# A change to a kernel

A Trainium2 kernel in raw Bass for eight cores. Each change is traced through the code before it is run; then its result is given, and at the end why.

## The inputs

From the reference program:

~~~python
D_MODEL = 1024
BATCH = 1
SEQ = 1024
DEPTH = 1
HEAD_DIM = 64
N_Q_HEADS = 8
N_KV_HEADS = 2
Q_PER_KV = N_Q_HEADS // N_KV_HEADS
ATTN_WIDTH = N_Q_HEADS * HEAD_DIM
KV_WIDTH = N_KV_HEADS * HEAD_DIM
WINDOW = 128
BLOCK = 128
N_BUCKETS = 32
MAX_DISTANCE = 128
CONV_WIDTH = D_MODEL - ATTN_WIDTH
CONV_GROUPS = 8
CONV_K = 3
IN_PROJ_WIDTH = ATTN_WIDTH + 2 * KV_WIDTH + 3 * CONV_WIDTH
D_FF = -(-8 * D_MODEL // (3 * 256)) * 256
N_MOD = 6
EPS = 1e-6
NEG_INF = -1e30
kernel_name = "hymba_swa_sink_shortconv_adaln_block"
_drawn_inputs = setup_inputs
def setup_inputs(seed: int = 0) -> dict:
    key = jax.random.key(seed)
    ks = jax.random.split(key, 20)
    f32 = jnp.float32
    n = lambda k, shape, scale: (jax.random.normal(k, shape, f32) * scale)
    return {
        "x": n(ks[0], (BATCH, SEQ, D_MODEL), 1.0),
        "c": n(ks[1], (BATCH, D_MODEL), 1.0),
        "rel_bias": n(ks[2], (N_BUCKETS, N_Q_HEADS), 0.5),
        "w_ada": n(ks[3], (DEPTH, D_MODEL, N_MOD * D_MODEL), D_MODEL ** -0.5),
        "b_ada": n(ks[4], (DEPTH, N_MOD * D_MODEL), 0.01),
        "g_norm1": 1.0 + n(ks[5], (DEPTH, D_MODEL), 0.02),
        "w_in": n(ks[6], (DEPTH, D_MODEL, IN_PROJ_WIDTH), D_MODEL ** -0.5),
        "sinks": n(ks[7], (DEPTH, N_Q_HEADS), 1.0),
        "conv_w": n(ks[8], (DEPTH, CONV_K, CONV_WIDTH), CONV_K ** -0.5),
        "g_attn_out": 1.0 + n(ks[9], (DEPTH, ATTN_WIDTH), 0.02),
        "g_conv_out": 1.0 + n(ks[10], (DEPTH, CONV_WIDTH), 0.02),
        "w_out": n(ks[11], (DEPTH, D_MODEL, D_MODEL), D_MODEL ** -0.5),
        "g_norm2": 1.0 + n(ks[12], (DEPTH, D_MODEL), 0.02),
        "w_gu": n(ks[13], (DEPTH, D_MODEL, 2 * D_FF), D_MODEL ** -0.5),
        "w_down": n(ks[14], (DEPTH, D_FF, D_MODEL), D_FF ** -0.5),
        "g_final": 1.0 + n(ks[15], (D_MODEL,), 0.02),
    }
def setup_inputs(seed=0):
    import zlib
    import numpy as np
    out = dict(_drawn_inputs(seed))
    spreads = {}
    factors = {'b_ada': 3.245,
     'g_norm1': 3.761,
     'sinks': 29.827,
     'g_attn_out': 69.672,
     'g_conv_out': 68.246,
     'g_norm2': 14.32,
     'g_final': 21.585}
    for name, (base, spread) in spreads.items():
        noise = np.random.default_rng([zlib.crc32(name.encode()), seed]).standard_normal(out[name].shape)
        drawn = base * np.exp(spread * noise) if base else spread * noise
        out[name] = __import__('jax').numpy.asarray(drawn.astype(out[name].dtype))
    for name, factor in factors.items():
        out[name] = (out[name] * factor).astype(out[name].dtype)
    return out
~~~

## The kernel

This version passes the check below. Parts that the changes do not touch are left out, as marked.

~~~python
from contextlib import ExitStack
import concourse.bass as bass
from concourse import mybir
CORES = 8
P = 128
SEQ = 1024
D = 1024
HEAD = 64
HQ = 8
HKV = 2
G = HQ // HKV
ATTN = HQ * HEAD
KVW = HKV * HEAD
CONV = D - ATTN
# ... lines 15 to 21 left out
MASKED = -1e30
KC = D // P
HALF = 512
CC = CONV // P
AC = ATTN // P
# ... lines 27 to 32 stand in the diff
V_GATTN = 3 * KC
V_GCONV = V_GATTN + AC
V_TAPS = V_GCONV + CC
V_BIAS = V_TAPS + TAPS * CC
V_SINK = V_BIAS + 4 * KC
V_SHIFT_BIAS, V_SCALE_BIAS = V_BIAS, V_BIAS + 2 * KC
V_THERE = V_SINK + HQ
V_COLS = V_THERE + 2
SLOTS = 6
SLOT = KC * HALF
GATE_AFTER = (5, 8)
# ... lines 44 to 52 stand in the diff
N_CHUNKS = len(ORDER)
AT = {chunk: n for n, chunk in enumerate(ORDER)}
C_KV, C_Q = AT["kv",], AT["q",]
C_CONV = [AT["conv", n] for n in range(3)]
C_WO = [AT["wo", half] for half in range(2)]
WD_CHUNKS = [(half, first, (2,) * ((min(KC, FC - first)) // 2)) for half in range(2) for first in range(0, FC, KC)]
WD_CHUNKS[-1] = (*WD_CHUNKS[-1][:2], (2, 2, 1, 1))
PARTS = [1] * N_CHUNKS
for _chunk, _parts in (*((("mod", i), MOD_BLOCKS) for i in range(2 * PAIRS)),
                       (("gu", 0), 4), (("gu", 1), 2), (("gu", FG - 2), 2), (("gu", FG - 1), 2)):
    PARTS[AT[_chunk]] = _parts
for _n, (_, _, _tiles) in enumerate(WD_CHUNKS):
    PARTS[AT["wd", _n]] = len(_tiles)
PT = 2
PG = KC // PT
PLAIN = 2
PIECES = [(AT["gu", n], q * PARTS[AT["gu", n]] // PG, PT * q, PT) for n in range(FG) for q in range(PG)]
DOWN_FIRST = len(PIECES)
DOWN_PIECES = []
# ... lines 72 to 81 left out
X2_SUMS = 6
# ... lines 83 to 88 left out
def hymba_block(nc, xs, cols, rowvecs, bias_tables, w_mod, w_gate, w_kv, w_q,
                w_conv, w_out, w_gu, w_down, out):
    ctx = ExitStack()
    with ctx:
        def sb(name, shape, dt=F32, stack=ctx):
            return stack.enter_context(nc.sbuf_tensor(name, shape, dt))
# ... lines 95 to 97 left out
        x2 = sb("x2", [P, 2, D])
# ... lines 99 to 101 left out
        row = sb("row", [P, 3, D])
        col = sb("col", [P, V_COLS])
        ident = sb("ident", [P, P])
        ones = sb("ones", [P, P])
        condz = sb("condz", [P, KC, 32])
        mod = sb("mod", [P, 2, 2, KC])
        sumsq = sb("sumsq", [P, 9])
        mean4 = sb("mean4", [P, 3])
        inv = sb("inv", [P, 6])
# ... lines 111 to 119 left out
        x1 = sb("x1", [P, D])
# ... lines 121 to 123 left out
        with ExitStack() as fa:
            xT = sb("xT", [P, KC, TOK], F32, fa)
            hT = sb("hT", [P, KC, TOK], F32, fa)
            bias = sb("bias", [P, HQ, TOK], F32, fa)
            with ExitStack() as fx:
                xn = sb("xn", [P, 2, D], F32, fx)
            s = sb("s", [P, HKV, G, TOK], F32, fa)
            pT = sb("pT", [P, HKV, 2, G, P], F32, fa)
            qT = sb("qT", [P, AC, P], F32, fa)
            kz = sb("kz", [P, HKV, TOK], F32, fa)
            vtok = sb("vtok", [P, 2, KVW], F32, fa)
            gate_c = sb("gate_c", [P, 2, TC], F32, fa)
            u = sb("u", [P, 2, TC], F32, fa)
            y = sb("y", [P, 2, P], F32, fa)
            conv = sb("conv", [P, CC, P], F32, fa)
# ... lines 139 to 144 stand in the diff
            act = sb("act", [P, 2, FC, P], F32R, fb)
            act_last = sb("act_last", [P, PLAIN, P], F32, fb)
            hid = sb("hid", [P, 2, 2 * P], F32, fb)
        x2g = x1n
        def flat(ap):
            return ap.rearrange("p a b -> p (a b)")
        stage = ring[:, SLOTS - 1, :]
# ... lines 152 to 173 stand in the diff
        loaded = [[sem(f"loaded{b}_{part}") for part in range(4)] for b in range(SLOTS)]
        def slot(n):
            return ring[:, n % SLOTS, :]
        def mod_block(i, b):
            return slot(AT["mod", i])[:, b * D:(b + 1) * D]
        def wait_loaded(engine, n, part=0):
# ... lines 180 to 183 left out
        def _(sp):
            def load(n, src, width, part=0, at=0):
                sp.dma_start(slot(n)[:, at:at + width], src).then_inc(loaded[n % SLOTS][part], 16)
            def block_of(src, at, width, tiles):
                return bass.AP(tensor=src.tensor, offset=src.offset + at * P * width, ap=[[tiles * width, P], [1, tiles * width]])
# ... lines 189 to 195 stand in the diff
                    kind, *which = ORDER[m]
                    if kind == "kv":
                        sp.wait_ge(S["kv_done"], 1)
                    elif kind == "q":
                        sp.wait_ge(S["q_done"], 1)
                    elif kind == "conv":
                        sp.wait_ge(S["conv_done"], (4 * which[0] + 3) // 3 + 1)
                    elif kind == "wo":
                        sp.wait_ge(S["out_done"], which[0] + 1)
                    elif kind == "mod":
# ... lines 206 to 220 stand in the diff
                elif kind == "wd":
                    half, first, tiles = WD_CHUNKS[which[0]]
                    at = 0
                    for part, w in enumerate(tiles):
                        load(n, block_of(w_down, half * FC + first + at, HALF, w), w * HALF, part, at * HALF)
                        at += w
                    continue
                elif kind in ("kv", "q"):
                    src = {"kv": w_kv, "q": w_q}[kind]
                else:
                    src = {"mod": w_mod, "conv": w_conv, "wo": w_out, "gu": w_gu}[kind][which[0]]
                width = src.shape[1] // PARTS[n]
                for part in range(PARTS[n]):
                    load(n, block_of(src, part, width, 1), width, part, part * width)
            for half in range(2):
                sp.wait_ge(S[("y_made", "y_made_v")[half]], 1)
                sp.dma_start(out[:, half * HALF:(half + 1) * HALF], x2g[:, half * HALF:(half + 1) * HALF]).then_inc(S["stored"], 16)
            sp.wait_ge(S["stored"], 32)
        @block.gpsimd
        def _(pool):
            pool.memset(ones[:], 1.0)
            pool.memset(ident[:], 0.0)
            pool.memset(mean4[:, 0:1], 4 * EPS)
            pool.drain()
            pool.affine_select(out=ident[:], in_=ident[:], compare_op=ALU.not_equal, fill=1.0, base=0,
# ... lines 246 to 252 stand in the diff
                pool.affine_select(out=bias[:, :, 0:P], in_=bias[:, :, 0:P], compare_op=ALU.is_ge, fill=MASKED, base=1 - P,
                                   pattern=[[0, HQ], [1, P]], channel_multiplier=1).then_inc(S["bias_masked"], 1)
            mask_bias()
            c_ = X2_PARTS[0]
            pool.wait_ge(S["x2_scaled"], 1)
            pool.tensor_tensor(x2g[:, c_], x2g[:, c_], x1[:, c_], ALU.add).then_inc(S["x2_begun"], 1)
            pool.wait_ge(S["x2_squared"], 1)
            pool.tensor_tensor(x2g[:, c_], x2g[:, c_], row[:, 2, c_], ALU.mult).then_inc(S["x2_gained"], 1)
        @block.scalar
        def _(a):
# ... lines 263 to 275 stand in the diff
                             accum_out=sumsq[:, t:t + 1]).then_inc(S["x_summed"], 1)
            a.drain()
            a.wait_ge(S["const_made"], 1)
            for t in range(2):
# ... lines 280 to 285 stand in the diff
                             ACT.Copy).then_inc(S["xT_copied"], 1)
# ... lines 287 to 300 stand in the diff
                r = slice(kv * HEAD, (kv + 1) * HEAD)
                a.activation(kz[r, kv, :], ps[r, B_KV, 0:TOK], ACT.Copy)
            a.activation(vtok[:].rearrange("p t n -> p (t n)"), ps[:, B_KV, TOK:2 * TOK], ACT.Copy).then_inc(S["kv_copied"], 1)
            a.wait_ge(S["q_done"], 1)
            a.activation(qT[:].rearrange("p j n -> p (j n)"), ps[:, B_Q, :], ACT.Copy).then_inc(S["q_copied"], 1)
            def exps(kv):
                a.wait_ge(S["max_ready"], kv + 1)
                for g in range(G):
                    a.activation(s[:, kv, g, :], s[:, kv, g, :], ACT.Exp, bias=negmax[:, kv, g:g + 1],
                                 accum_out=psums[:, kv, g:g + 1])
                a.activation(esink[:, kv, :], sinkarg[:, kv, :], ACT.Exp).then_inc(S["probs_ready"], 1)
            def normalise(kv):
                a.wait_ge(S["den_ready"], kv + 1)
                for g in range(G):
                    ins = a.activation(s[:, kv, g, :], s[:, kv, g, :], ACT.Copy, scale=rden[:, kv, g:g + 1])
                ins.then_inc(S["probs_normed"], 1)
            def copy_c(i):
                a.wait_ge(S["conv_done"], i + 1)
                if i >= 2:
                    a.wait_ge(S["conv_made"], i - 1)
                a.activation(gate_c[:, i % 2, :], ps[:, B_CONV[i % 2], 0:TC], ACT.Copy).then_inc(S["c_copied"], 1)
            def copy_pT(kv):
                a.wait_ge(S["probs_turned"], kv + 1)
                b = B_PROBS[kv]
                a.activation(pT[:, kv].rearrange("p c g q -> p (c g q)"), ps[:, b:b + 2, :].rearrange("p c n -> p (c n)"),
                             ACT.Copy).then_inc(S["pT_copied"], 1)
# ... lines 327 to 333 stand in the diff
            normalise(0)
            normalise(1)
            copy_c(0)
            copy_c(1)
            square_conv(0)
            copy_pT(0)
            copy_pT(1)
            square_conv(1)
# ... lines 342 to 358 stand in the diff
                a.wait_ge(S["x1_made"], half + 1)
                a.activation(x1T[:, 4 * half:4 * half + 4, :].rearrange("p k n -> p (k n)"), x1[:, half * HALF:(half + 1) * HALF], ACT.Square,
# ... lines 361 to 367 stand in the diff
                a.activation(x1n[:, c_], x1[:, c_], ACT.Copy, scale=inv[:, 2:3]).then_inc(S["x1_scaled"], 1)
            for half in range(2):
                a.wait_ge(S["x1_turned"], half + 1)
                a.activation(flat(x1T[:, 4 * half:4 * half + 4, :]), ps[:, B_X1T + half, :], ACT.Copy).then_inc(S["x1T_copied"], 1)
            a.drain()
            def high_h2(g):
                a.wait_ge(S["mod_made"], PAIRS + g + 1)
                for k in (2 * g, 2 * g + 1):
                    ins = a.activation(h2[:, 0, k, :], x1T[:, k, :], ACT.Identity, scale=mod[:, 1, 1, k:k + 1], bias=mod[:, 1, 0, k:k + 1])
                ins.then_inc(S["h2_hi"], 1)
            def high(p):
                chunk, part, first, tiles = PIECES[p]
# ... lines 380 to 382 left out
                a.activation(whi[:, p % HIGHS, 0:tiles, :].rearrange("p k n -> p (k n)"),
                             slot(chunk)[:, first * HALF:(first + tiles) * HALF], ACT.Copy).then_inc(S["w_hi"], 1)
            def silu(n):
                a.wait_ge(S["piece_done"], PG * (n + 1))
                if n >= 2:
                    a.wait_ge(S["hid_turned"], n - 1)
                a.activation(hid[:, n % 2, :], ps[:, B_GU[n % 2], 0:2 * P], ACT.Silu).then_inc(S["silu_done"], 1)
            def act_high(n):
# ... lines 391 to 402 stand in the diff
                    if n >= 1:
                        high(PG * n + q)
                if n >= 1:
                    silu(n - 1)
                if n >= 2:
                    act_high(n - 2)
                if n - 2 in GATE_AFTER:
                    half = GATE_AFTER.index(n - 2)
                    make_gate(1, half, B_G2[half])
# ... lines 412 to 418 left out
            a.activation(act_last[:].rearrange("p k n -> p (k n)"), ps[:, B_HID[(FG - 1) % 2], 0:2 * P], ACT.Copy).then_inc(S["act_copied"], 1)
            act_high(FG - 1)
            def square_x2(n):
# ... lines 422 to 425 left out
                c_ = X2_PARTS[n]
                a.activation(flat(ps[:, B_GU[0]:B_GU[1] + 1, :])[:, c_], x2g[:, c_], ACT.Square,
                             accum_out=sumsq[:, X2_SUMS + n:X2_SUMS + n + 1]).then_inc(S["x2_squared"], 1)
            for p in range(DOWN_FIRST + 4, len(PIECES)):
                high(p)
            a.activation(root[:, 5:6], mean4[:, 0:1], ACT.Sqrt)
            square_x2(0)
            square_x2(1)
# ... lines 434 to 440 stand in the diff
        @block.vector
        def _(v):
            def inv_sqrt(n, dst, src, width, part, done=None):
                m4, g, w = (nwt[:, i:i + 1] for i in range(3))
                v.tensor_scalar(m4, src, -4.0 / width, part, ALU.mult, ALU.subtract)
                v.wait_ge(S["rooted"], n + 1)
                v.reciprocal(g, root[:, n:n + 1])
                v.drain()
                v.scalar_tensor_tensor(w, g, m4, g, ALU.mult, ALU.mult)
                v.drain()
                ins = v.scalar_tensor_tensor(dst, w, 3.0, g, ALU.add, ALU.mult)
                if done is not None:
                    ins.then_inc(done, 1)
# ... lines 454 to 462 stand in the diff
                v.tensor_scalar(xn[:, t, :], x2[:, t, :], inv[:, t:t + 1], None, ALU.mult).then_inc(S["x_scaled"], 1)
            def take_row(j):
                sub, half = divmod(j, 2)
                if j >= 2:
                    v.wait_ge(S["gate_summed"], j - 1)
                v.wait_ge(S["gate_multiplied"], j + 1)
                v.tensor_tensor(arow[:, j % 2, :], ps[:, B_MULT[j], :], row[:, sub, half * HALF:(half + 1) * HALF], ALU.add).then_inc(S["gate_row"], 1)
            def dot(i, b):
                wait_loaded(v, AT["mod", i], b)
                w = mod_block(i, b)
                v.scalar_tensor_tensor(w, w, 1.0, condb[:], ALU.mult, ALU.mult, accum_out=raw[:, i, b:b + 1]).then_inc(S["mod_dotted"], 1)
            def finish_pair(sub, pair):
                i = sub * PAIRS + pair
                v.drain()
# ... lines 477 to 481 left out
                v.tensor_tensor(mod[:, sub, 0, 2 * pair:2 * pair + 2], raw[:, i, 1::2], col[:, b:b + 2], ALU.add).then_inc(S["mod_made"], 1)
            def make_pair(sub, pair, first=0):
                for b in range(first, MOD_BLOCKS):
                    dot(sub * PAIRS + pair, b)
                finish_pair(sub, pair)
            v.wait_ge(S["cols_loaded"], 16)
            v.tensor_scalar(col[:, V_SCALE_BIAS:V_SCALE_BIAS + 2 * KC], col[:, V_SCALE_BIAS:V_SCALE_BIAS + 2 * KC], 1.0, None, ALU.add)
            v.wait_ge(S["condb_made"], 1)
# ... lines 490 to 492 left out
            v.wait_ge(S["bias_masked"], 1)
            v.tensor_scalar(bias[:, :, P:TOK], bias[:, :, P:TOK], col[:, V_THERE + 1:V_THERE + 2], None, ALU.add)
            v.drain()
            def softmax(kv):
                heads = slice(kv * G, (kv + 1) * G)
                b = B_SCORES[kv]
                v.wait_ge(S["scores_done"], kv + 1)
                v.scalar_tensor_tensor(s[:, kv], ps[:, b:b + 2, :].rearrange("p b (g k) -> p (b g) k", g=2), HEAD ** -0.5,
                                       bias[:, heads, ::-1], ALU.mult, ALU.add).then_inc(S["scores_read"], 1)
                v.drain()
                v.tensor_reduce(top[:, kv, :], s[:, kv], AX.X, ALU.max)
                v.drain()
                v.scalar_tensor_tensor(negmax[:, kv, :], top[:, kv, :], -1.0, nsink[:, heads], ALU.mult, ALU.min)
                v.drain()
                v.tensor_tensor(sinkarg[:, kv, :], negmax[:, kv, :], col[:, V_SINK + kv * G:V_SINK + (kv + 1) * G],
                                ALU.add).then_inc(S["max_ready"], 1)
            def denominators(kv):
                v.wait_ge(S["probs_ready"], kv + 1)
                v.tensor_tensor(rden[:, kv, :], psums[:, kv, :], esink[:, kv, :], ALU.add)
                v.drain()
                v.reciprocal(rden[:, kv, :], rden[:, kv, :]).then_inc(S["den_ready"], 1)
            def gated_conv(i):
                bank, uu, yy = ps[:, B_CONV[i % 2], :], u[:, i % 2, :], y[:, i % 2, :]
                v.wait_ge(S["c_copied"], i + 1)
                v.tensor_tensor(uu, bank[:, TC:2 * TC], gate_c[:, i % 2, :], ALU.mult)
                v.drain()
                v.tensor_scalar(uu[:, 0:HALO], uu[:, 0:HALO], col[:, V_THERE:V_THERE + 1], None, ALU.mult)
                v.drain()
                tap = V_TAPS + i
                v.tensor_scalar(yy, uu[:, 0:P], col[:, tap:tap + 1], None, ALU.mult)
                for j in range(1, TAPS):
                    v.drain()
                    v.scalar_tensor_tensor(yy, uu[:, j:j + P], col[:, tap + j * CC:tap + j * CC + 1], yy, ALU.mult, ALU.add)
                v.drain()
                v.tensor_tensor(conv[:, i, :], bank[:, 2 * TC:2 * TC + P], yy, ALU.mult).then_inc(S["conv_made"], 1)
            softmax(0)
            softmax(1)
            denominators(0)
            denominators(1)
            gated_conv(0)
# ... lines 533 to 563 stand in the diff
                v.wait_ge(S["x1T_copied"], g // 2 + 1)
                for k in (2 * g, 2 * g + 1):
                    v.tensor_scalar(h2_full[:, k, :], x1T[:, k, :], mod[:, 1, 1, k:k + 1], mod[:, 1, 0, k:k + 1], ALU.mult, ALU.add)
                v.drain()
            def low_h2(g):
                v.wait_ge(S["h2_hi"], g + 1)
                k = slice(2 * g, 2 * g + 2)
                v.tensor_tensor(h2[:, 1, k, :], h2_full[:, k, :], h2[:, 0, k, :], ALU.subtract).then_inc(S["h2_lo"], 1)
            def low(p):
                chunk, part, first, tiles = PIECES[p]
                v.wait_ge(S["w_hi"], p + 1)
                if p >= LOWS:
                    v.wait_ge(S["piece_done"], p - LOWS + 1)
# ... lines 577 to 587 stand in the diff
            full_h2(3)
            low_h2(3)
            def hidden(n):
                v.wait_ge(S["silu_done"], n + 1)
                v.tensor_tensor(hid[:, n % 2, :], ps[:, B_GU[n % 2], 2 * P:4 * P], hid[:, n % 2, :], ALU.mult).then_inc(S["hid_made"], 1)
            def act_low(n):
                v.wait_ge(S["act_hi"], n + 1)
                v.tensor_tensor(act[:, 1, 2 * n:2 * n + 2, :].rearrange("p k n -> p (k n)"), ps[:, B_HID[n % 2], 0:2 * P],
                                act[:, 0, 2 * n:2 * n + 2, :].rearrange("p k n -> p (k n)"), ALU.subtract).then_inc(S["act_lo"], 1)
# ... lines 597 to 611 left out
            def scale_x2(n):
                c_ = X2_PARTS[n]
# ... lines 614 to 619 left out
            def add_x1(n):
                c_ = X2_PARTS[n]
                v.tensor_tensor(x2g[:, c_], x2g[:, c_], x1[:, c_], ALU.add).then_inc(S["x2_made"], 1)
# ... lines 623 to 627 left out
            v.drain()
            add_x1(1)
            add_x1(2)
            v.wait_ge(S["x2_squared"], 1)
            v.tensor_scalar(mean4[:, 2:3], sumsq[:, X2_SUMS:X2_SUMS + 1], 4.0 / D, 4 * EPS, ALU.mult, ALU.add)
            v.drain()
            v.wait_ge(S["x2_squared"], 2)
# ... lines 635 to 641 stand in the diff
            pe.wait_ge(S["const_made"], 1)
            pe.wait_ge(S["c_loaded"], 16)
# ... lines 644 to 651 stand in the diff
                wait_loaded(pe, chunk)
                for k in range(KC):
                    g = k % 4
                    ins = pe.matmul(ps[32 * g:32 * g + 32, B_MULT[j], :], condz[:, k, :], w[:, k, :], start=k < 4, stop=k >= 4)
                ins.then_inc(S["gate_multiplied"], 1)
            def sum_gate(j, bank):
                pe.wait_ge(S["gate_row"], j + 1)
                pe.matmul(ps[:, bank, :], ones[:], arow[:, j % 2, :], start=True, stop=True).then_inc(S["gate_summed"], 1)
            for t in range(2):
                pe.wait_ge(S["x_scaled"], t + 1)
# ... lines 662 to 672 stand in the diff
            wait_loaded(pe, C_KV)
            for k in range(KC):
                pe.wait_ge(S["h_made"], k + 1)
                ends = dict(stop=k == KC - 1, skip_group_check=True)
                pe.matmul(ps[:, B_KV, 0:TOK], kv[:, 0, k, :], hT[:, k, :], start=k == 0, **ends)
                for t in range(2):
                    ins = pe.matmul(ps[:, B_KV, TOK + t * KVW:TOK + (t + 1) * KVW], hT[:, k, t * P:(t + 1) * P], kv[:, 1, k, :], start=False, **ends)
                if k == 0:
                    wait_loaded(pe, C_Q)
                if k == KC - 1:
                    ins.then_inc(S["kv_done"], 1)
                for j in range(AC):
                    ins = pe.matmul(ps[:, B_Q, j * P:(j + 1) * P], wq[:, j, k, :], hT[:, k, P:TOK], start=k == 0 and j == 0, **ends)
            ins.then_inc(S["q_done"], 1)
            def conv_tile(i):
                if i >= 2:
                    pe.wait_ge(S["conv_made"], i - 1)
                for m in range(3):
                    tile = 3 * i + m
                    chunk = C_CONV[tile // 4]
                    wait_loaded(pe, chunk)
                    w = slot(chunk).rearrange("p (t k n) -> p t k n", t=4, k=KC)
                    width = P if m == 2 else TC
                    for k in range(KC):
                        ins = pe.matmul(ps[:, B_CONV[i % 2], m * TC:m * TC + width], w[:, tile % 4, k, :], hT[:, k, TOK - width:TOK],
                                        start=k == 0, stop=k == KC - 1)
                ins.then_inc(S["conv_done"], 1)
            def turn_probs(kv_):
                pe.wait_ge(S["probs_normed"], kv_ + 1)
                for c_ in range(2):
                    for g in range(G):
                        ins = pe.transpose(ps[:, B_PROBS[kv_] + c_, g * P:(g + 1) * P], s[:, kv_, g, c_ * P:(c_ + 1) * P], ident[:])
                ins.then_inc(S["probs_turned"], 1)
            def pv(kv_):
                pe.wait_ge(S["pT_copied"], kv_ + 1)
                for c_ in range(2):
                    ins = pe.matmul(ps[kv_ * HEAD:(kv_ + 1) * HEAD, B_ATTN, :], vtok[:, c_, kv_ * HEAD:(kv_ + 1) * HEAD],
                                    pT[:, kv_, c_].rearrange("p g q -> p (g q)"), start=c_ == 0, stop=c_ == 1)
                ins.then_inc(S["pv_done"], 1)
# ... lines 712 to 719 stand in the diff
                ins.then_inc(S["scores_done"], 1)
            conv_tile(0)
            conv_tile(1)
            turn_probs(0)
            pe.wait_ge(S["scores_read"], 2)
            turn_probs(1)
# ... lines 726 to 758 stand in the diff
                ins = pe.transpose(ps[:, B_X1T + k // 4, (k % 4) * P:(k % 4 + 1) * P], x1n[:, k * P:(k + 1) * P], ident[:])
                if k % 4 == 3:
                    ins.then_inc(S["x1_turned"], 1)
            def high_products(p, bank, lhs, first_tile, tiles, start):
                pe.wait_ge(S["w_hi"], p + 1)
                for q in range(tiles):
                    for m in range(2):
                        pe.matmul(ps[:, bank, :], lhs[:, m, first_tile + q, :], whi[:, p % HIGHS, q, :], start=start and q == 0 and m == 0, stop=False)
            def low_products(p, bank, lhs, first_tile, tiles, stop):
                pe.wait_ge(S["w_lo"], p + 1)
                for q in range(tiles):
                    ins = pe.matmul(ps[:, bank, :], lhs[:, 0, first_tile + q, :], wlo[:, p % LOWS, q, :], start=False, stop=stop and q == tiles - 1)
# ... lines 771 to 778 left out
            for n in range(FG):
                if n >= 2:
                    pe.wait_ge(S["hid_made"], n - 1)
                for q in range(PG + 1):
                    if n == 0 and q < PG:
                        pe.wait_ge(S["h2_lo"], q + 1)
# ... lines 785 to 795 left out
            def low_down(n):
                half, first, tiles = DOWN_PIECES[n]
                low_products(DOWN_FIRST + n, B_DOWN[half], act, first, tiles, half == 0 and first + tiles == FC)
            for n, (half, first, tiles) in enumerate(DOWN_PIECES):
                if n == 1:
                    turn_hidden(FG - 1)
                if half == 0:
                    pe.wait_ge(S["act_lo"], (first + tiles) // 2)
# ... lines 804 to 808 left out
            for q in range(PLAIN):
                wait_loaded(pe, N_CHUNKS - 1, PARTS[N_CHUNKS - 1] - PLAIN + q)
                at = (FC - PLAIN - WD_CHUNKS[-1][1] + q) * HALF
# ... lines 812 to 824 left out
def kernel(x, c, rel_bias, w_ada, b_ada, g_norm1, w_in, sinks, conv_w, g_attn_out, g_conv_out, w_out,
# ... lines 826 to 853 left out
    for half, first, widths in WD_CHUNKS:
# ... lines 855 to 857 left out
    cols = np.concatenate(
# ... lines 859 to 876 left out
    for core in range(CORES):
        there = core > 0
        own = {
            "xs": np.ascontiguousarray(blocks[core:core + 2].transpose(1, 0, 2)),
            "cols": np.concatenate([cols, np.tile(np.array([[float(there), 0.0 if there else MASKED]], np.float32), (P, 1))], axis=1),
# ... lines 882 to 891 left out
~~~

## The check

Each version is built for the chip and then run in the instruction-level simulator with its race detector on. The run must end, and the outputs must be finite and agree with the reference within bounds. A version can fail by a data race, a semaphore race, a deadlock, NaN or inf, wrong values, a read of memory that it has not written, or a refusal by the build. The simulator fills memory that was never written with NaN and refuses most reads of bytes that still belong to an earlier tile. The race detector takes semaphore waits and drains, with what follows from them, as order. Queue order serves between TensorE's matmuls and transposes, except in the row-tile case below; on another engine it does not order a compute instruction's write after an earlier compute instruction's read, whatever the distance. It also counts as data races, when nothing orders them, two engines on one PSUM bank and 32-partition quadrant, reads included; two matmuls from different row tiles of one tiling mode into one bank and quadrant; and two Pool instructions in which different Q7 cores both read or both write the same 16 partitions, the cores being counted from each operand's start partition. A wait on an engine's compute instruction covers its earlier compute instructions. Most reads of SBUF or PSUM bytes last written under another tensor's name are refused, padding included.

## Change 1, to the kernel above

~~~diff
--- before.py
+++ after.py
@@ -27,6 +27,9 @@
 FC = FF // P
 FG = FF // (2 * P)
 DIAGS = 2 * P
+SHIFTS = 8
+WINDOW_ROWS = P // 2 + SHIFTS
+WINDOWS = DIAGS // SHIFTS - WINDOW_ROWS // SHIFTS + 1
 TOK = 2 * P
 TC = P + HALO
 V_COND, V_GN1, V_GN2 = 0, KC, 2 * KC
@@ -44,9 +47,9 @@
 GATES = [(2, 0), (2, 1), (5, 0), (5, 1)]
 PAIRS = KC // 2
 MOD_BLOCKS = 4
-ORDER = [("mod", 0), ("kv",), ("q",), ("mod", 1), ("mod", 2), ("mod", 3)]
-ORDER += [("conv", 0), ("conv", 1), ("conv", 2), ("gate", 0), ("gate", 1), ("wo", 0), ("wo", 1)]
-ORDER += [("mod", PAIRS + pair) for pair in range(PAIRS)]
+ORDER = [("mod", 0), ("mod", 1), ("mod", 2), ("kv",), ("q",), ("mod", 3)]
+ORDER += [("conv", 0), ("conv", 1), ("conv", 2), ("mod", PAIRS), ("gate", 0), ("gate", 1), ("wo", 0), ("wo", 1)]
+ORDER += [("mod", PAIRS + pair) for pair in range(1, PAIRS)]
 for _g in range(FG):
     ORDER += [("gu", _g)] + [("gate", 2 + half) for half in range(2) if GATE_AFTER[half] == _g]
 ORDER += [("wd", n) for n in range(6)]
@@ -139,6 +142,7 @@
             sq = sb("sq", [P, KC, P], F32, fa)
             mT = sb("mT", [P, KC, P], F32, fa)
             x1T = sb("x1T", [P, KC, P], F32, fa)
+            norm = sb("norm", [P, 2, 4, P], F32, fa)
         with ExitStack() as fb:
             whi = sb("whi", [P, HIGHS, PT, HALF], F32R, fb)
             wlo = sb("wlo", [P, LOWS, PT, HALF], F32R, fb)
@@ -152,22 +156,21 @@
         tables = stage[0:BUCKETS, 0:HQ + DIAGS]
         rtab = tables[:, 0:HQ]
         onehot = tables[:, HQ:HQ + DIAGS]
-        diag = flat(mT[0:HQ])[:, 0:DIAGS]
-        diag_dram = nc.dram_tensor("diag_dram", (HQ, DIAGS), F32, kind="Internal").ap()
+        windows = flat(mT[0:WINDOW_ROWS])[:, 0:WINDOWS * HQ]
         ps = ctx.enter_context(nc.psum_tensor("ps", [P, 8, HALF], F32))
         B_KV, B_Q, B_SCORES, B_CONV = 0, 1, (2, 4), (6, 7)
-        B_PROBS, B_ATTN, B_RMS, B_G1, B_WO_ATTN, B_WO_CONV, B_X1T = (0, 2), 4, (5, 5), (0, 1), (2, 3), (6, 7), 2
-        B_GAIN, B_DIAG, B_GU, B_HID, B_DOWN, B_G2 = 6, 7, (0, 1), (2, 3), (4, 5), (6, 7)
-        B_COND, B_MULT = 4, (0, 1, 6, 7)
+        B_PROBS, B_ATTN, B_RMS, B_G1, B_WO, B_X1T = (0, 2), 4, (5, 6), (0, 1), (2, 3), 4
+        B_GAIN, B_WINDOWS, B_GU, B_HID, B_DOWN, B_G2 = 4, 7, (0, 1), (2, 3), (4, 5), (6, 7)
+        B_COND, B_MULT, B_BIAS = 4, (0, 1, 6, 7), 6
         names = """cols_loaded rows_loaded table_loaded x_loaded
             c_loaded cond_spread condb_made
-            const_made kz_cleared row_cleared condz_cleared cond_made gain_spread gain_copied diag_summed diag_made diag_stored bias_loaded bias_masked
+            const_made kz_cleared row_cleared condz_cleared cond_made gain_spread gain_copied windows_made windows_copied bias_spread bias_copied bias_masked
             x_summed rooted mean_made x_scaled x_turned xT_copied
             gate_multiplied gate_row gate_summed mod_dotted mod_made gate_made h_made
             kv_done kv_copied q_done q_copied scores_done scores_read max_ready probs_ready den_ready probs_normed
-            probs_turned pT_copied pv_done attn_squared attn_summed conv_done
+            probs_turned pT_copied pv_done attn_squared attn_summed conv_done group_rooted
             c_copied conv_made conv_squared conv_summed m_attn_made m_conv_made
-            out_done out_attn_done group_copied x1_made x1_inv x1_squared x1_scaled x1_turned x1T_copied h2_hi h2_lo
+            out_done x1_made x1_inv x1_squared x1_scaled x1_turned x1T_copied h2_hi h2_lo
             w_hi w_lo piece_done silu_done hid_made hid_turned act_hi act_lo act_copied
             down_done x2_scaled x2_begun x2_made x2_squared x2_gained y_inv y_made y_made_v stored""".split()
         S = {n: sem(n) for n in names}
@@ -189,7 +192,7 @@
             def wait_slot(n):
                 m = n - SLOTS
                 if m == -1:
-                    sp.wait_ge(S["diag_made"], 1)
+                    sp.wait_ge(S["windows_made"], 1)
                 elif m >= 0 and ORDER[m][0] in ("gu", "wd"):
                     sp.wait_ge(S["w_lo"], sum(piece[0] <= m for piece in PIECES))
                 elif m >= 0:
@@ -206,15 +209,9 @@
                         sp.wait_ge(S["mod_dotted"], MOD_BLOCKS * (which[0] + 1))
                     else:
                         sp.wait_ge(S["gate_multiplied"], which[0] + 1)
+            sp.dma_start(col[:], cols).then_inc(S["cols_loaded"], 16)
             sp.dma_start(x2[:], xs).then_inc(S["x_loaded"], 16)
             for n, (kind, *which) in enumerate(ORDER):
-                if n == AT["mod", 1]:
-                    sp.wait_ge(S["diag_made"], 1)
-                    sp.dma_start(diag_dram, diag).then_inc(S["diag_stored"], 16)
-                elif n == C_CONV[0]:
-                    sp.wait_ge(S["diag_stored"], 16)
-                    sp.dma_start(bias[:, :, 0:P], bass.AP(tensor=diag_dram.tensor, offset=0,
-                                                          ap=[[1, P], [DIAGS, HQ], [1, P]])).then_inc(S["bias_loaded"], 16)
                 wait_slot(n)
                 if kind == "gate":
                     src = w_gate[which[0]]
@@ -246,7 +243,7 @@
                                pattern=[[-1, P]], channel_multiplier=1).then_inc(S["const_made"], 1)
             pool.memset(kz[:], 0.0).then_inc(S["kz_cleared"], 1)
             def mask_bias():
-                pool.wait_ge(S["bias_loaded"], 16)
+                pool.wait_ge(S["bias_copied"], 1)
                 pool.affine_select(out=bias[:, :, P:TOK], in_=bias[:, :, 0:P], compare_op=ALU.is_gt, fill=MASKED, base=P - 1,
                                    pattern=[[0, HQ], [-1, P]], channel_multiplier=-1)
                 pool.drain()
@@ -263,13 +260,9 @@
             def take_root(n, src, width, part):
                 a.activation(root[:, n:n + 1], src, ACT.Sqrt, scale=4.0 / width, bias=part).then_inc(S["rooted"], 1)
             a.dma_start(condb[0:1, :], rowvecs[:, 3 * D:4 * D]).then_inc(S["c_loaded"], 16)
-            a.dma_start(col[:], cols).then_inc(S["cols_loaded"], 16)
             a.dma_start(tables, bias_tables).then_inc(S["table_loaded"], 16)
             a.wait_ge(S["row_cleared"], 1)
             a.dma_start(flat(row[0:1]), rowvecs[:, 0:3 * D]).then_inc(S["rows_loaded"], 16)
-            a.wait_ge(S["cols_loaded"], 16)
-            a.wait_ge(S["condz_cleared"], 1)
-            a.activation(condz[:, :, 0], col[:, V_COND:V_COND + KC], ACT.Silu).then_inc(S["cond_made"], 1)
             a.wait_ge(S["x_loaded"], 16)
             for t in range(2):
                 a.activation(xT[:, 4 * t:4 * t + 4, :].rearrange("p k n -> p (k n)"), x2[:, t, :], ACT.Square,
@@ -280,6 +273,9 @@
                 take_root(t, sumsq[:, t:t + 1], D, mean4[:, 0:1])
             a.wait_ge(S["cond_spread"], 1)
             a.activation(condb[:], flat(ps[:, B_COND:B_COND + 2, :]), ACT.Silu).then_inc(S["condb_made"], 1)
+            a.wait_ge(S["cols_loaded"], 16)
+            a.wait_ge(S["condz_cleared"], 1)
+            a.activation(condz[:, :, 0], col[:, V_COND:V_COND + KC], ACT.Silu).then_inc(S["cond_made"], 1)
             for t in range(2):
                 a.wait_ge(S["x_turned"], t + 1)
                 a.activation(xT[:, :, t * P:(t + 1) * P], ps[:, 2 * t:2 * t + 2, :].rearrange("p b (k n) -> p (b k) n", n=P),
@@ -287,14 +283,22 @@
             def make_gate(sub, half, bank):
                 a.wait_ge(S["gate_summed"], 2 * sub + half + 1)
                 a.activation(row[:, sub, half * HALF:(half + 1) * HALF], ps[:, bank, :], ACT.Copy).then_inc(S["gate_made"], 1)
+            a.wait_ge(S["windows_made"], 1)
+            a.activation(windows, ps[0:WINDOW_ROWS, B_WINDOWS, 0:WINDOWS * HQ], ACT.Copy).then_inc(S["windows_copied"], 1)
             a.wait_ge(S["gain_spread"], 1)
             a.activation(row[:, 2, :], flat(ps[:, B_GAIN:B_GAIN + 2, :]), ACT.Copy).then_inc(S["gain_copied"], 1)
             a.drain()
-            for pair in range(PAIRS):
+            def make_h(pair):
                 a.wait_ge(S["mod_made"], pair + 1)
                 for k in (2 * pair, 2 * pair + 1):
                     a.activation(hT[:, k, :], xT[:, k, :], ACT.Identity, scale=mod[:, 0, 1, k:k + 1],
                                  bias=mod[:, 0, 0, k:k + 1]).then_inc(S["h_made"], 1)
+            make_h(0)
+            a.wait_ge(S["bias_spread"], 1)
+            a.activation(bias[:, :, 0:P].rearrange("p h (b s) -> p h b s", s=SHIFTS),
+                         flat(ps[:, B_BIAS:B_BIAS + 2, :]).rearrange("p (s b h) -> p h b s", s=SHIFTS, h=HQ), ACT.Copy).then_inc(S["bias_copied"], 1)
+            for pair in range(1, PAIRS):
+                make_h(pair)
             a.wait_ge(S["kz_cleared"], 1)
             a.wait_ge(S["kv_done"], 1)
             for kv in range(HKV):
@@ -327,7 +331,6 @@
             def square_conv(i):
                 a.wait_ge(S["conv_made"], i + 1)
                 a.activation(sq[:, AC + i, :], conv[:, i, :], ACT.Square).then_inc(S["conv_squared"], 1)
-                a.activation(mT[:, AC + i, :], conv[:, i, :], ACT.Copy, scale=col[:, V_GCONV + i:V_GCONV + i + 1]).then_inc(S["m_conv_made"], 1)
             exps(0)
             exps(1)
             a.drain()
@@ -342,17 +345,12 @@
             copy_c(2)
             a.wait_ge(S["pv_done"], 2)
             a.activation(sq[:, 0:AC, :].rearrange("p j n -> p (j n)"), ps[:, B_ATTN, :], ACT.Square).then_inc(S["attn_squared"], 1)
-            for j in range(AC):
-                ins = a.activation(mT[:, j, :], ps[:, B_ATTN, j * P:(j + 1) * P], ACT.Copy, scale=col[:, V_GATTN + j:V_GATTN + j + 1])
-            ins.then_inc(S["m_attn_made"], 1)
             square_conv(2)
             copy_c(3)
             square_conv(3)
             for n, summed in enumerate(("attn_summed", "conv_summed")):
                 a.wait_ge(S[summed], 1)
-                a.activation(sumsq[:, 4 + n:5 + n], ps[:, B_RMS[n], 0:1], ACT.Copy).then_inc(S["group_copied"], 1)
-                a.drain()
-                take_root(2 + n, sumsq[:, 4 + n:5 + n], (ATTN, CONV)[n], mean4[:, 0:1])
+                a.activation(norm[:, n, 0, :], ps[:, B_RMS[n], 0:P], ACT.Sqrt, scale=4.0 / (ATTN, CONV)[n], bias=mean4[:, 0:1]).then_inc(S["group_rooted"], 1)
             make_gate(0, 0, B_G1[0])
             make_gate(0, 1, B_G1[1])
             for half in range(2):
@@ -361,7 +359,7 @@
                              accum_out=sumsq[:, 2 + half:3 + half]).then_inc(S["x1_squared"], 1)
             a.drain()
             a.wait_ge(S["mean_made"], 1)
-            take_root(4, sumsq[:, 3:4], D, mean4[:, 1:2])
+            take_root(2, sumsq[:, 3:4], D, mean4[:, 1:2])
             a.wait_ge(S["x1_inv"], 1)
             for half in range(2):
                 c_ = slice(half * HALF, (half + 1) * HALF)
@@ -391,12 +389,12 @@
                 a.wait_ge(S["hid_turned"], n + 1)
                 a.activation(act[:, 0, 2 * n:2 * n + 2, :].rearrange("p k n -> p (k n)"), ps[:, B_HID[n % 2], 0:2 * P], ACT.Copy).then_inc(S["act_hi"], 1)
             high_h2(0)
+            high_h2(1)
+            high_h2(2)
             high(0)
-            high_h2(1)
+            high_h2(3)
             high(1)
-            high_h2(2)
             high(2)
-            high_h2(3)
             high(3)
             for n in range(FG):
                 for q in range(PG):
@@ -434,7 +432,7 @@
             square_x2(2)
             a.drain()
             a.wait_ge(S["mean_made"], 2)
-            take_root(5, sumsq[:, X2_SUMS + 2:X2_SUMS + 3], D, mean4[:, 2:3])
+            take_root(3, sumsq[:, X2_SUMS + 2:X2_SUMS + 3], D, mean4[:, 2:3])
             a.wait_ge(S["x2_gained"], 1)
             a.wait_ge(S["y_inv"], 1)
             a.activation(x2g[:, 0:HALF], x2g[:, 0:HALF], ACT.Copy, scale=inv[:, 3:4]).then_inc(S["y_made"], 1)
@@ -454,9 +452,7 @@
                 v.drain()
             v.memset(row[:, 0:2, :], 0.0).then_inc(S["row_cleared"], 1)
             v.memset(condz[:], 0.0).then_inc(S["condz_cleared"], 1)
-            v.wait_ge(S["table_loaded"], 16)
-            v.wait_ge(S["diag_summed"], 1)
-            v.tensor_copy(diag, ps[0:HQ, B_DIAG, 0:DIAGS]).then_inc(S["diag_made"], 1)
+            v.wait_ge(S["const_made"], 1)
             for t in range(2):
                 v.wait_ge(S["x_summed"], t + 1)
                 inv_sqrt(t, inv[:, t:t + 1], sumsq[:, t:t + 1], D, mean4[:, 0:1])
@@ -533,31 +529,49 @@
             gated_conv(1)
             gated_conv(2)
             gated_conv(3)
+            def group_norm(n, summed, width):
+                root_, m4, g, w = (norm[:, n, i, :] for i in range(4))
+                v.wait_ge(S[summed], 1)
+                v.tensor_scalar(m4, ps[:, B_RMS[n], 0:P], -4.0 / width, mean4[:, 0:1], ALU.mult, ALU.subtract)
+                v.wait_ge(S["group_rooted"], n + 1)
+                v.reciprocal(g, root_)
+                v.drain()
+                v.tensor_tensor(w, g, g, ALU.mult)
+                v.drain()
+                v.tensor_tensor(w, w, m4, ALU.mult)
+                v.drain()
+                v.scalar_tensor_tensor(w, w, 3.0, g, ALU.add, ALU.mult)
+                v.drain()
+                return w
+            def merge_attn():
+                w = group_norm(0, "attn_summed", ATTN)
+                for j in range(AC):
+                    ins = v.scalar_tensor_tensor(mT[:, j, :], ps[:, B_ATTN, j * P:(j + 1) * P], col[:, V_GATTN + j:V_GATTN + j + 1], w, ALU.mult, ALU.mult)
+                ins.then_inc(S["m_attn_made"], 1)
+            def merge_conv():
+                w = group_norm(1, "conv_summed", CONV)
+                for i in range(CC):
+                    ins = v.scalar_tensor_tensor(mT[:, AC + i, :], conv[:, i, :], col[:, V_GCONV + i:V_GCONV + i + 1], w, ALU.mult, ALU.mult)
+                ins.then_inc(S["m_conv_made"], 1)
+            merge_attn()
             v.wait_ge(S["rows_loaded"], 16)
             take_row(0)
             take_row(1)
-            v.wait_ge(S["group_copied"], 1)
-            inv_sqrt(2, inv[:, 4:5], sumsq[:, 4:5], ATTN, mean4[:, 0:1])
-            v.wait_ge(S["group_copied"], 2)
-            inv_sqrt(3, inv[:, 5:6], sumsq[:, 5:6], CONV, mean4[:, 0:1])
+            merge_conv()
             make_pair(1, 0)
             for half in range(2):
                 c_ = slice(half * HALF, (half + 1) * HALF)
                 v.wait_ge(S["gate_made"], half + 1)
-                v.wait_ge(S["out_attn_done"], half + 1)
-                v.scalar_tensor_tensor(x1[:, c_], ps[:, B_WO_ATTN[half], :], inv[:, 4:5], row[:, 0, c_], ALU.mult, ALU.mult)
-                v.drain()
-                v.tensor_tensor(x1[:, c_], x1[:, c_], x2[:, 1, c_], ALU.add)
                 v.wait_ge(S["out_done"], half + 1)
-                v.scalar_tensor_tensor(row[:, 0, c_], ps[:, B_WO_CONV[half], :], inv[:, 5:6], row[:, 0, c_], ALU.mult, ALU.mult)
-                v.drain()
-                v.tensor_tensor(x1[:, c_], x1[:, c_], row[:, 0, c_], ALU.add).then_inc(S["x1_made"], 1)
+                v.tensor_tensor(x1[:, c_], ps[:, B_WO[half], :], row[:, 0, c_], ALU.mult)
+                v.drain()
+                v.tensor_tensor(x1[:, c_], x1[:, c_], x2[:, 1, c_], ALU.add).then_inc(S["x1_made"], 1)
             v.wait_ge(S["x1_squared"], 1)
             v.tensor_scalar(mean4[:, 1:2], sumsq[:, 2:3], 4.0 / D, 4 * EPS, ALU.mult, ALU.add).then_inc(S["mean_made"], 1)
             dot(PAIRS + 1, 0)
             v.drain()
             v.wait_ge(S["x1_squared"], 2)
-            inv_sqrt(4, inv[:, 2:3], sumsq[:, 3:4], D, mean4[:, 1:2], S["x1_inv"])
+            inv_sqrt(2, inv[:, 2:3], sumsq[:, 3:4], D, mean4[:, 1:2], S["x1_inv"])
             make_pair(1, 1, 1)
             def full_h2(g):
                 v.drain()
@@ -577,11 +591,11 @@
                 v.tensor_tensor(wlo[:, p % LOWS, 0:tiles, :].rearrange("p k n -> p (k n)"),
                                 slot(chunk)[:, first * HALF:(first + tiles) * HALF],
                                 whi[:, p % HIGHS, 0:tiles, :].rearrange("p k n -> p (k n)"), ALU.subtract).then_inc(S["w_lo"], 1)
-            make_pair(1, 2)
             full_h2(0)
             low_h2(0)
             full_h2(1)
             low_h2(1)
+            make_pair(1, 2)
             full_h2(2)
             low_h2(2)
             make_pair(1, 3)
@@ -635,7 +649,7 @@
             v.scalar_tensor_tensor(mean4[:, 2:3], sumsq[:, X2_SUMS + 1:X2_SUMS + 2], 4.0 / D, mean4[:, 2:3], ALU.mult, ALU.add).then_inc(S["mean_made"], 1)
             v.drain()
             v.wait_ge(S["x2_squared"], 3)
-            inv_sqrt(5, inv[:, 3:4], sumsq[:, X2_SUMS + 2:X2_SUMS + 3], D, mean4[:, 2:3], S["y_inv"])
+            inv_sqrt(3, inv[:, 3:4], sumsq[:, X2_SUMS + 2:X2_SUMS + 3], D, mean4[:, 2:3], S["y_inv"])
             v.scalar_tensor_tensor(x2g[:, HALF:D], x2g[:, HALF:D], inv[:, 3:4], row[:, 2, HALF:D], ALU.mult, ALU.mult).then_inc(S["y_made_v"], 1)
         @block.tensor
         def _(pe):
@@ -644,8 +658,6 @@
             for b in range(2):
                 ins = pe.matmul(ps[:, B_COND + b, :], ones[0:1, :], condb[0:1, b * HALF:(b + 1) * HALF], start=True, stop=True)
             ins.then_inc(S["cond_spread"], 1)
-            pe.wait_ge(S["table_loaded"], 16)
-            pe.matmul(ps[0:HQ, B_DIAG, 0:DIAGS], rtab, onehot, start=True, stop=True).then_inc(S["diag_summed"], 1)
             def multiply_gate(j):
                 chunk = AT["gate", j]
                 w = slot(chunk).rearrange("p (k n) -> p k n", k=KC)
@@ -662,11 +674,23 @@
                 for k in range(KC):
                     ins = pe.transpose(ps[:, 2 * t + k // 4, (k % 4) * P:(k % 4 + 1) * P], xn[:, t, k * P:(k + 1) * P], ident[:])
                 ins.then_inc(S["x_turned"], 1)
+            pe.wait_ge(S["table_loaded"], 16)
+            for b in range(WINDOWS):
+                ins = pe.matmul(ps[0:WINDOW_ROWS, B_WINDOWS, b * HQ:(b + 1) * HQ], onehot[:, b * SHIFTS:b * SHIFTS + WINDOW_ROWS], rtab, start=True, stop=True)
+            ins.then_inc(S["windows_made"], 1)
             pe.wait_ge(S["rows_loaded"], 16)
-            pe.wait_ge(S["diag_made"], 1)
+            pe.wait_ge(S["condb_made"], 1)
             for b in range(2):
                 ins = pe.matmul(ps[:, B_GAIN + b, :], ones[0:1, :], row[0:1, 2, b * HALF:(b + 1) * HALF], start=True, stop=True)
             ins.then_inc(S["gain_spread"], 1)
+            pe.wait_ge(S["windows_copied"], 1)
+            width = P // SHIFTS * HQ
+            for t in range(2):
+                at = t * (P // 2) // SHIFTS * HQ
+                for s_ in range(SHIFTS):
+                    ins = pe.matmul(ps[t * (P // 2):(t + 1) * (P // 2), B_BIAS + s_ * width // HALF, s_ * width % HALF:s_ * width % HALF + width],
+                                    ident[0:WINDOW_ROWS, s_:s_ + P // 2], windows[:, at:at + width], start=True, stop=True)
+            ins.then_inc(S["bias_spread"], 1)
             kv = slot(C_KV).rearrange("p (t k n) -> p t k n", t=4, k=KC)
             wq = slot(C_Q).rearrange("p (t k n) -> p t k n", t=AC, k=KC)
             pe.wait_ge(S["xT_copied"], 2)
@@ -712,8 +736,8 @@
             pe.wait_ge(S["kv_copied"], 1)
             pe.wait_ge(S["q_copied"], 1)
             pe.wait_ge(S["cond_made"], 1)
-            pe.wait_ge(S["condb_made"], 1)
             pe.wait_ge(S["gain_copied"], 1)
+            pe.wait_ge(S["bias_copied"], 1)
             for kv_ in range(HKV):
                 for g in range(G):
                     ins = pe.matmul(ps[:, B_SCORES[kv_] + g // 2, (g % 2) * TOK:(g % 2 + 1) * TOK], qT[:, g, :], kz[:, kv_, :], start=True, stop=True)
@@ -726,33 +750,29 @@
             conv_tile(2)
             pv(0)
             pv(1)
+            conv_tile(3)
             pe.wait_ge(S["attn_squared"], 1)
             for j in range(AC):
-                ins = pe.matmul(ps[:, B_RMS[0], 0:1], sq[:, j, :], ones[:, 0:1], start=j == 0, stop=j == AC - 1)
+                ins = pe.matmul(ps[:, B_RMS[0], 0:P], ones[:], sq[:, j, :], start=j == 0, stop=j == AC - 1)
             ins.then_inc(S["attn_summed"], 1)
-            conv_tile(3)
-            def project(half, bank, first, last, done):
+            multiply_gate(0)
+            multiply_gate(1)
+            pe.wait_ge(S["conv_squared"], CC)
+            for i in range(CC):
+                ins = pe.matmul(ps[:, B_RMS[1], 0:P], ones[:], sq[:, AC + i, :], start=i == 0, stop=i == CC - 1)
+            ins.then_inc(S["conv_summed"], 1)
+            sum_gate(0, B_G1[0])
+            sum_gate(1, B_G1[1])
+            for half in range(2):
                 wait_loaded(pe, C_WO[half])
                 w = slot(C_WO[half]).rearrange("p (k n) -> p k n", k=KC)
-                for m in range(first, last):
-                    ins = pe.matmul(ps[:, bank[half], :], mT[:, m, :], w[:, m, :], start=m == first, stop=m == last - 1)
-                ins.then_inc(S[done], 1)
-            multiply_gate(0)
-            multiply_gate(1)
-            pe.wait_ge(S["m_attn_made"], 1)
-            sum_gate(0, B_G1[0])
-            sum_gate(1, B_G1[1])
-            project(0, B_WO_ATTN, 0, AC, "out_attn_done")
-            pe.wait_ge(S["conv_squared"], CC)
-            pe.wait_ge(S["group_copied"], 1)
-            for i in range(CC):
-                ins = pe.matmul(ps[:, B_RMS[1], 0:1], sq[:, AC + i, :], ones[:, 0:1], start=i == 0, stop=i == CC - 1)
-            ins.then_inc(S["conv_summed"], 1)
-            pe.wait_ge(S["m_conv_made"], CC)
-            project(0, B_WO_CONV, AC, KC, "out_done")
-            pe.wait_ge(S["group_copied"], 2)
-            project(1, B_WO_ATTN, 0, AC, "out_attn_done")
-            project(1, B_WO_CONV, AC, KC, "out_done")
+                for m in range(KC):
+                    if m == 0:
+                        pe.wait_ge(S["m_attn_made"], 1)
+                    elif m == AC:
+                        pe.wait_ge(S["m_conv_made"], 1)
+                    ins = pe.matmul(ps[:, B_WO[half], :], mT[:, m, :], w[:, m, :], start=m == 0, stop=m == KC - 1)
+                ins.then_inc(S["out_done"], 1)
             for k in range(KC):
                 if k % 4 == 0:
                     pe.wait_ge(S["x1_scaled"], k // 4 + 1)
~~~

### Trace

1. Hunks in the diff's order.
- Constants: SHIFTS 8, WINDOW_ROWS 72, WINDOWS 32-9+1 = 24.
- ORDER moves mod 1 and mod 2 ahead of kv, and mod 4 ahead of the gates.
- `norm`, [P,2,4,P], 4 KiB, is added in `fa`.
- `diag` and its DRAM bounce go; `windows` is a view of `mT`. Banks: B_RMS (5,6), B_WO (2,3), B_X1T 4, B_GAIN 4, B_WINDOWS 7, B_BIAS 6. Semaphores are renamed to match.
- SP: slot 5 waits `windows_made`; the cols load moves here; the diag DMAs go.
- Pool: `mask_bias` waits `bias_copied`.
- ACT: the condz Silu moves later; windows and bias copies are added; `make_h` is split; gained mT copies go; the group root becomes a Sqrt over 128 columns; roots are renumbered; high_h2 is reordered.
- Vector: the diag copy goes; `group_norm` and two merges appear; x1 is simplified; `make_pair(1, 2)` moves.
- PE: windows and bias matmuls, RMS sums with all of `ones`, one projection loop per half.

2. ORDER and slots. The chunks are 0 mod0, 1 mod1, 2 mod2, 3 kv, 4 q, 5 mod3, 6-8 conv, 9 mod4, 10-11 gates, 12-13 wo, 14-16 mod5-7, 17 gu0. The waits: n=5 on `windows_made`; n=6, 7, 8 on `mod_dotted` 4, 8, 12; n=9 on `kv_done`; n=10 on `q_done`; n=11 on `mod_dotted` 16; n=12, 13, 14 on `conv_done` 2, 3, 4; n=15 on `mod_dotted` 20; n=16, 17 on `gate_multiplied` 1, 2; n=18 on `out_done` 1. Mods still rise in index, so the counts fit. Could n=5 starve? `windows_made` needs the table and the x transposes, neither of which needs a ring chunk. No cycle appears. The body of `wait_loaded` is left out.

3. Bias values. The window matmul gives windows[r, 8b+h] = diag[h, 8b+r], with r below 72; at b=23 it slices onehot 184:256, the end of the table. The second matmul's `ident[0:WINDOW_ROWS, s_:s_ + P // 2]` selects row s_+p', and `at` is 64t, that is, window 8t. Column s_*128+8b+h on partition 64t+p' thus holds diag[h, 64t+8b+s_+p'] = diag[h, p+n] with n = 8b+s_. The removed DMA read diag[h, p+n] too. Last trip: t=1, s_=7 uses columns 64:192 of windows, bank 7 at 384:512, and index at most 254. The copy's "(s b h)" has strides 128, 8, 1, which matches.

4. Banks of the early part. Windows sit in bank 7, and ACT's copy gives `windows_copied`, awaited before bias matmuls write 6 and 7. Gain takes 4 and 5 after `condb_made`, whose read of 4 and 5 is then over. Scores take 2-5 after `gain_copied`; conv takes 6 and 7 after `bias_copied`. Output partitions start at 0 and 64, from one row start, so no second row tile enters. ACT reads 6 and 7 only after `bias_spread`.

5. Lifetime of `mT`. PE reads windows before `bias_spread`; vector writes `mT` only after `attn_summed`, a later PE increment, which covers both that read and ACT's write before it. `const_made` covers ident and ones, and the added `v.wait_ge(S["const_made"], 1)` covers mean4's first column.

6. Moved ACT work. condz is written after `condz_cleared` and `cols_loaded`; PE waits `cond_made` before the scores, ahead of multiply_gate. Roots run 0, 1, 2, 3 in both `take_root` and `inv_sqrt`, so the `rooted` waits of n+1 agree.

7. Group norm, n=0. PE sums into `ps[:, B_RMS[0], 0:P]`, bank 5, all 128 partitions. Bank 5 was the last scores bank; PE has passed `scores_read` 2, so the write is ordered. The last matmul increments `attn_summed`. ACT then does:
`a.wait_ge(S[summed], 1)` and `a.activation(norm[:, n, 0, :], ps[:, B_RMS[n], 0:P], ACT.Sqrt, ...)`, incrementing `group_rooted`.
Vector does `v.wait_ge(S[summed], 1)`, then `v.tensor_scalar(m4, ps[:, B_RMS[n], 0:P], -4.0 / width, ...)`, and only afterwards `v.wait_ge(S["group_rooted"], n + 1)`.
Are the two reads of bank 5 ordered? Both are released by the same increment. ACT's read comes before `group_rooted`, but the vector's read comes before its wait on it. The other direction needs a vector increment after the m4 read that ACT awaits before its Sqrt. The vector's last increment before it is `conv_made` 4, and ACT's square_conv(3) waits for that, which is earlier than the read. Nothing orders them.

8. What this costs. The Trainium skill's PSUM page says that two engines on one bank and quadrant collide, ScalarE read with VectorE read included, and that hardware does not arbitrate. The check counts reads as well. The removed code had ACT copy the sum into `sumsq` first, with the vector reading SBUF after `group_copied`, so this overlap is new.

9. n=1 repeats it in bank 6. After `conv_summed`, ACT's Sqrt and the vector's m4 read in `merge_conv` share the bank. The vector's increments between the trips, `m_attn_made` and `gate_row`, precede its bank 6 read, so they do not help.

10. The remaining merge. `merge_attn` reads bank 4 while ACT's square of it finished before `attn_squared`, which PE awaited ahead of `attn_summed`; that pair is ordered. Its operands are one PSUM input, a pointer scalar from `col`, and SBUF `w`, so only one tensor comes from PSUM. `w` is drained at every rewrite.

11. Projection and x1. PE waits m_attn_made at m=0 and m_conv_made at m=4; the vector supplies both without awaiting `out_done`. take_row needs gate_multiplied 1 and 2, issued before `conv_squared` is awaited. Banks 2 and 3 were emptied by `copy_pT(1)`, which pv(1) awaited. x1T takes 4 and 5 after `x1_scaled`, well past the merges.

12. h2 order. Vector does groups 0 and 1, then `make_pair(1, 2)`, group 2, `make_pair(1, 3)`, group 3. ACT's high_h2(2) needs `mod_made` 7, and the vector reaches that after `h2_hi` 2, which ACT has already given. high_h2(3) needs 8 and follows likewise. No circular wait. `norm` is dead before `fb` tensors are written, as x1 depends on `m_conv_made`.

13. Weighing. The arithmetic, slot waits and bank handovers of the rest hold in the printed lines. The one fault found is the pair of unordered PSUM reads, on bank 5 first and bank 6 later. It rests on a missing ordering edge and so exists on every schedule. The forecast is a data race report for ScalarE and VectorE on the RMS bank.

Verdict before the run: it fails with a data race (chance of passing: 4 in 100).

### Result

The version failed with a data race.

~~~text
PsumBankConflict: PSUM bank conflict (core 0): Activation READ(ps) and the earlier DVE READ(ps) both use PSUM bank 5, partitions 0-31, and nothing orders them: the earlier instruction is DVE instruction #80 and engine Activation is only synchronized with DVE instructions through #79.
Prior Instruction I-739 : DVE TensorScalarPtr wait:S[attn_summed]>=1 out=[dt.float32@norm_set+128:[[1024, 128], [1, 128]]] in=[dt.float32@ps_set+2560:[[4096, 128], [1, 128]], -0.0078125, dt.float32@mean4_set:[[3, 128], [1, 1]]] op0=AluOpType.mult reverse0=False op1=AluOpType.subtract reverse1=False apply_transpose=False is_tensor_scalar_addr=False is_scalar_tensor_tensor=False is_tensor_tensor_scan=False negate_second_output=False 
Current Instruction I-291 : ACT Activation wait:S[attn_summed]>=1 out=[dt.float32@norm_set:[[1024, 128], [1, 128]]] in=[dt.float32@ps_set+2560:[[4096, 128], [1, 128]], dt.float32@mean4_set:[[3, 128], [1, 1]], 0.0078125, 0] func=ActivationFunctionType.Sqrt  update:S[group_rooted]++1
~~~

## Trying a fix

Steps 7 and 9 found it. The message's DVE instruction I-739 is the m4 `tensor_scalar` and I-291 is ACT's Sqrt, both released by `attn_summed` on bank 5. ACT is synchronized only through DVE #79, not #80. Waiting for `group_rooted` before the m4 read orders banks 5 and 6 alike.

~~~diff
--- before.py
+++ after.py
@@ -533,6 +533,6 @@
                 root_, m4, g, w = (norm[:, n, i, :] for i in range(4))
                 v.wait_ge(S[summed], 1)
+                v.wait_ge(S["group_rooted"], n + 1)
                 v.tensor_scalar(m4, ps[:, B_RMS[n], 0:P], -4.0 / width, mean4[:, 0:1], ALU.mult, ALU.subtract)
-                v.wait_ge(S["group_rooted"], n + 1)
                 v.reciprocal(g, root_)
                 v.drain()
~~~

Each Sqrt increments `group_rooted` on completion, so the m4 read now follows ACT's read in both trips. No new cycle appears: ACT's first Sqrt needs `conv_made` 4, given before `merge_attn`, and the second needs `conv_summed`, which PE reaches without `m_attn_made`. The counts stay 1 and 2, and no space is added. What remains is a second fault hidden behind the first, in a left-out line, an overlay or the values; the printed handovers make that unlikely. Chance of passing: 88 in 100.

The patched version passed the check.

The run confirms that the patch cures the reported pair; the patched version was not run on a chip. Bank 6 is ordered by the same line, though no message named it and no run tested it alone. The patch gives up the overlap of the m4 `tensor_scalar` with the Sqrt. Vector's wait for `S[summed]` stays but is now redundant, as the Sqrt already waited for that count.

## Why change 1 failed

The deciding rule is that two engines on one bank and quadrant must be ordered, reads included; the check states it, and so does the Trainium skill's PSUM page. In the passing kernel ACT copied the sum into `sumsq`, and Vector read SBUF after `group_copied`.

A chip would be at risk too: that page measured ScalarE-read with VectorE-read colliding, with an error and mostly wrong data. This kernel on a chip is not run.

The trace in hindsight. Step 7 decided it, and step 9 carried it to bank 6, where the patched version waits for `group_rooted` 2 before the m4 read.

Step 4 is false in "ACT reads 6 and 7 only after `bias_spread`": the windows copy reads bank 7 after `windows_made`, before `bias_spread`. That copy is ordered by `windows_copied`, so the outcome stands.

Step 2 noted that the body of `wait_loaded` is left out. The patched version shares the ring order, bias windows and h2 order of steps 2, 3 and 12, so the simulator has no objection to them.

To carry over. When a change makes ScalarE and VectorE both read one PSUM bank and quadrant, check that one engine's read waits for the other's completion, since a shared producer semaphore orders neither against the other.
